# A change to a kernel

A Trainium2 kernel in Tile. Each change is traced through the code before it is run; then its result is given, and at the end why.

## The inputs

From the reference program:

~~~python
D_MODEL = 1024
BATCH = 1
SEQ = 1024
DEPTH = 1
CHUNK = 64
MEM_LEN = 256
CONV_DIM = D_MODEL
CONV_WIDTH = 3
SB_HEADS = 16
SB_HEAD_DIM = 64
SB_DIM = SB_HEADS * SB_HEAD_DIM
SB_BLOCK = 128
X_HEADS = 4
X_HEAD_DIM = 256
X_DIM = X_HEADS * X_HEAD_DIM
N_BRANCH = 3
D_FF = 4 * D_MODEL
EPS = 1e-6
IN_SPLITS = [CONV_DIM, CONV_DIM, CONV_DIM, SB_DIM, SB_DIM, SB_DIM, X_DIM, N_BRANCH * D_MODEL]
IN_COLS = int(sum(IN_SPLITS))
kernel_name = "hybrid_conv_stickbreaking_memxattn_block"
_drawn_inputs = setup_inputs
def setup_inputs(seed: int = 0) -> dict:
    key = jax.random.key(seed)
    ks = jax.random.split(key, 20)
    f32 = jnp.float32
    def nrm(k, shape, fan_in):
        return jax.random.normal(k, shape, f32) * (fan_in ** -0.5)
    def gain(k, shape):
        return 1.0 + 0.02 * jax.random.normal(k, shape, f32)
    L = DEPTH
    return {
        "x": jax.random.normal(ks[0], (BATCH, SEQ, D_MODEL), f32),
        "mem": jax.random.normal(ks[1], (BATCH, MEM_LEN, D_MODEL), f32),
        "g_mix": gain(ks[2], (L, D_MODEL)),
        "g_mem": gain(ks[3], (L, D_MODEL)),
        "w_in": nrm(ks[4], (L, D_MODEL, IN_COLS), D_MODEL),
        "conv_w": nrm(ks[5], (L, CONV_WIDTH, CONV_DIM), CONV_WIDTH),
        "w_conv_out": nrm(ks[6], (L, CONV_DIM, D_MODEL), CONV_DIM),
        "w_sb_out": nrm(ks[7], (L, SB_DIM, D_MODEL), SB_DIM),
        "q_norm_g": gain(ks[8], (L, X_HEAD_DIM)),
        "k_norm_g": gain(ks[9], (L, X_HEAD_DIM)),
        "w_mem_kv": nrm(ks[10], (L, D_MODEL, 2 * X_DIM), D_MODEL),
        "w_x_out": nrm(ks[11], (L, X_DIM, D_MODEL), X_DIM),
        "w_out": nrm(ks[12], (L, D_MODEL, D_MODEL), D_MODEL),
        "g_mlp": gain(ks[13], (L, D_MODEL)),
        "w_up": nrm(ks[14], (L, D_MODEL, D_FF), D_MODEL),
        "w_down": nrm(ks[15], (L, D_FF, D_MODEL), D_FF),
    }
def setup_inputs(seed=0):
    import zlib
    import numpy as np
    out = dict(_drawn_inputs(seed))
    spreads = {}
    factors = {'g_mix': 2.896, 'g_mem': 8.0, 'q_norm_g': 8.0, 'k_norm_g': 8.0, 'g_mlp': 12.154}
    for name, (base, spread) in spreads.items():
        noise = np.random.default_rng([zlib.crc32(name.encode()), seed]).standard_normal(out[name].shape)
        drawn = base * np.exp(spread * noise) if base else spread * noise
        out[name] = __import__('jax').numpy.asarray(drawn.astype(out[name].dtype))
    for name, factor in factors.items():
        out[name] = (out[name] * factor).astype(out[name].dtype)
    return out
~~~

## The kernel

This version passes the check below. Parts that the changes do not touch are left out, as marked.

~~~python
from contextlib import ExitStack
import numpy as np
import concourse.bass as bass
import concourse.tile as tile
from concourse import mybir
from concourse.masks import make_identity
from concourse._compat import with_exitstack
F32 = mybir.dt.float32
F32R = mybir.dt.float32r
AF = mybir.ActivationFunctionType
ALU = mybir.AluOpType
AX = mybir.AxisListType
P = 128
T = 1024
D = 1024
M = 256
KT = D // P
NPAIR = 8
NXH = 4
NM = M // P
# ... lines 21 to 23 left out
C_CONV, C_GMIX, C_GMEM, C_GMLP, C_GQ, C_GK, C_N = 0, 24, 32, 40, 48, 50, 52
CT_H, CT_B, CT_C, CT_Q, CT_K, CT_XQ, CT_G = 0, 8, 16, 24, 32, 48, 56
N_PAGES = 40
def f32v(ap):
    return ap.bitcast(F32)
@with_exitstack
def block_kernel(ctx, tc, x, mem, small, w_in, w_v, w_kv, w_co, w_so, w_xo, w_out, w_up, w_dn, out):
    nc = tc.nc
    const = ctx.enter_context(tc.tile_pool(name="const", bufs=1))
    rawp = ctx.enter_context(tc.tile_pool(name="rawp", bufs=4))
    whlp = ctx.enter_context(tc.tile_pool(name="whlp", bufs=3))
    pgp = ctx.enter_context(tc.tile_pool(name="pgp", bufs=N_PAGES))
    stp = ctx.enter_context(tc.tile_pool(name="stp", bufs=8))
    hpp = ctx.enter_context(tc.tile_pool(name="hpp", bufs=3))
    ps_d = ctx.enter_context(tc.tile_pool(name="ps_d", bufs=3, space=bass.MemoryType.PSUM))
    ps_z = ctx.enter_context(tc.tile_pool(name="ps_z", bufs=2, space=bass.MemoryType.PSUM))
    ps_t = ctx.enter_context(tc.tile_pool(name="ps_t", bufs=2, space=bass.MemoryType.PSUM))
    ps_o = ctx.enter_context(tc.tile_pool(name="ps_o", bufs=1, space=bass.MemoryType.PSUM))
    dram = ctx.enter_context(tc.tile_pool(name="dram", bufs=1, space=bass.MemoryType.DRAM))
    uid = [0]
    def nm(s):
        uid[0] += 1
        return f"{s}_{uid[0]}"
    def page(dt=F32R, shape=(P, 1024)):
        return pgp.tile(list(shape), dt, tag="pg", name=nm("pg"))
    def stat(n):
        return stp.tile([P, n], F32, tag=f"st{n}", name=nm("st"))
    def pd():
        return ps_d.tile([P, 512], F32, tag="d", name=nm("d"))
    def pz():
        return ps_z.tile([P, 512], F32, tag="z", name=nm("z"))
    def pt():
        return ps_t.tile([P, 512], F32, tag="t", name=nm("t"))
    def po():
        return ps_o.tile([P, 512], F32, tag="o", name=nm("o"))
    def load(src):
        raw = rawp.tile([P, 1024], F32, tag="raw", name=nm("raw"))
        nc.sync.dma_start(out=raw, in_=src)
        return raw
    pin = [True]
# ... lines 64 to 69 left out
    def halves(raw, paged=False):
        if paged:
            hl = (page(), page())
        else:
            w = whlp.tile([P, 2, 1024], F32R, tag="whl", name=nm("whl"))
            hl = (w[:, 0, :], w[:, 1, :])
        split_w(raw, hl)
        return hl
    def unit(src, paged=False):
        return halves(load(src), paged)
    def split(src, hi, lo, scale=None):
        if scale is None:
            nc.scalar.copy(hi, src)
            nc.vector.tensor_tensor(out=lo, in0=src, in1=f32v(hi), op=ALU.subtract)
        else:
            nc.scalar.activation(hi, src, AF.Copy, scale=scale)
            nc.vector.scalar_tensor_tensor(
                out=lo, in0=src, scalar=scale, in1=f32v(hi), op0=ALU.mult, op1=ALU.subtract
            )
    def mm3(ps, pairs):
        n = len(pairs)
        for i, ((ah, al), (bh, bl)) in enumerate(pairs):
# ... lines 92 to 94 left out
    def cut(hl, a, b):
        return (hl[0][:, a:b], hl[1][:, a:b])
    ident = const.tile([P, P], F32, name="ident")
    make_identity(nc, ident)
    sm = const.tile([P, C_N], F32, name="sm")
# ... lines 100 to 102 left out
    ones = const.tile([P, 1], F32, name="ones")
# ... lines 104 to 106 left out
    def rstd(ss, n, dim):
        a = stat(n)
        nc.vector.tensor_scalar(
            out=a, in0=ss, scalar1=1.0 / dim, scalar2=EPS, op0=ALU.mult, op1=ALU.add
        )
        r = stat(n)
        nc.gpsimd.tensor_tensor(out=r, in0=a, in1=mhalf[:, 0:n], op=ALU.pow)
        return r
    def normed(src):
        ss = stat(1)
        xn = page(F32)
        nc.scalar.activation(xn, src, AF.Square, accum_out=ss)
# ... lines 119 to 125 stand in the diff
            t = page(F32)
            nc.sync.dma_start(out=t, in_=src[r0 + i * P : r0 + (i + 1) * P, :])
            tiles.append(t)
        return tiles
    def norm_transpose(rows, dst, gcol):
        n = len(rows) * P
        for k in range(KT):
            tp = pt()
            for i, r in enumerate(rows):
                nc.tensor.transpose(tp[:, i * P : (i + 1) * P], r[:, k * P : (k + 1) * P], ident)
            hi, lo = dst(k)
            split(tp[:, 0:n], hi, lo, scale=sm[:, gcol + k : gcol + k + 1])
            yield
    def run(gen):
        for _ in gen:
            pass
    def chain(*gens):
        for g in gens:
            yield from g
    def fill(gen, n):
        for _ in range(n):
            next(gen, None)
    def weave(a, b, n=1):
        for _ in a:
            fill(b, n)
        run(b)
    def mm3_steps(ps, pairs, cuts=2):
        n = len(pairs)
        for i, ((ah, al), (bh, bl)) in enumerate(pairs):
            nc.tensor.matmul(ps, lhsT=ah, rhs=bh, start=i == 0, stop=False)
            nc.tensor.matmul(ps, lhsT=ah, rhs=bl, start=False, stop=False)
            nc.tensor.matmul(ps, lhsT=al, rhs=bh, start=False, stop=i == n - 1)
            if (i + 1) % (n // cuts) == 0:
                yield
# ... lines 160 to 166 stand in the diff
        got = []
# ... lines 168 to 217 stand in the diff
                ps,
                [
                    (cut(mem_t[k], i * P, (i + 1) * P), cut(us[k // 4], (k % 4) * 256, (k % 4) * 256 + 256))
                    for k in range(KT)
                ],
# ... lines 223 to 232 stand in the diff
        for h in range(NXH):
            nc.scalar.activation(
                junk[:, h * 256 : h * 256 + 256],
                kn[i][:, h * 256 : h * 256 + 256],
                AF.Square,
                accum_out=ss[:, h : h + 1],
            )
        r = rstd(ss, 4, 256)
        for h in range(NXH):
# ... lines 242 to 247 stand in the diff
    xrows = load_rows(x, 0, 4)
    mts = [normed(t) for t in mrows]
    mnt = [(page(), page()) for _ in range(2)]
    mem_t = [cut(mnt[k // 4], (k % 4) * M, (k % 4 + 1) * M) for k in range(KT)]
    kv_split(0)
    run(norm_transpose(mts, lambda k: mem_t[k], C_GMEM))
    kv_split(1)
    kv_load(2)
# ... lines 256 to 287 stand in the diff
            for d2 in range(2):
                for i in range(NM):
                    nc.tensor.transpose(
                        tp[:, d2 * M + i * P : d2 * M + (i + 1) * P],
                        kn[i][:, (2 * dp + d2) * P : (2 * dp + d2 + 1) * P],
                        ident,
                    )
            yield
            for d2 in range(2):
# ... lines 297 to 318 stand in the diff
        for tp2 in range(2):
            ps = pz()
            for t2 in range(2):
                t = 4 * th + 2 * tp2 + t2
                mm3(
                    ps[:, t2 * M : t2 * M + M],
                    [(cut(q[d2], t * P, (t + 1) * P), kx(h, d2)) for d2 in range(2)],
                )
            t0 = 4 * th + 2 * tp2
# ... lines 328 to 332 left out
            for t2 in range(2):
                nc.scalar.activation(
# ... lines 335 to 337 left out
                    scale=sc[:, t0 + t2 : t0 + t2 + 1],
# ... lines 339 to 346 left out
    def x_transpose(p):
        pT = (page(), page())
        for i in range(NM):
            tp = pt()
            for t4 in range(4):
                nc.tensor.transpose(tp[:, t4 * P : (t4 + 1) * P], p[:, t4, i * P : (i + 1) * P], ident)
            split(tp, pT[0][:, i * 512 : i * 512 + 512], pT[1][:, i * 512 : i * 512 + 512])
        return pT
    def x_values(h, th, pT):
        for d2 in range(2):
            ps = pd()
            c0 = h * 256 + d2 * P
            mm3(ps, [(cut(vx[i], c0, c0 + P), cut(pT, i * 512, i * 512 + 512)) for i in range(NM)])
            ob = hpp.tile([P, 512], F32, tag="hp", name=nm("ox"))
            nc.scalar.copy(ob, ps)
            nc.gpsimd.dma_start(out=o_scr[1][2 * h + d2][:, th * 512 : th * 512 + 512], in_=ob)
    def v_steps():
        us = [unit(w_v[0, kp], True) for kp in range(4)]
        for cg in range(2):
            un = []
            for j in range(8):
                if cg == 0 and j >= 4:
                    un.append(unit(w_v[1, j - 4], True))
                ps = pd()
                yield from mm3_steps(
# ... lines 372 to 378 stand in the diff
                    ],
                )
                vv = hpp.tile([P, 512], F32, tag="hp", name=nm("vv"))
                nc.scalar.copy(vv, ps)
                nc.gpsimd.dma_start(
# ... lines 384 to 412 stand in the diff
        w = unit(w_in[CT_K + p])
        for th in range(2):
            s = slice(th * 512, th * 512 + 512)
            def done(ps):
                nc.scalar.copy(ka[A, s], ps[A])
                nc.scalar.copy(kb[B, s], ps[B])
                nc.vector.tensor_tensor(out=la[A, s], in0=ps[A], in1=f32v(ka[A, s]), op=ALU.subtract)
                nc.vector.tensor_tensor(out=lb[B, s], in0=ps[B], in1=f32v(kb[B, s]), op=ALU.subtract)
            yield from project_steps(w, th, done)
        for t_, to, from_ in ((ka, B, A), (kb, A, B), (la, B, A), (lb, A, B)):
# ... lines 423 to 425 left out
        for th in range(2):
            s = slice(th * 512, th * 512 + 512)
            def done(ps):
                nc.scalar.copy(qa[A, s], ps[A])
                nc.scalar.copy(qb[B, s], ps[B])
                nc.vector.tensor_tensor(out=qa[B, s], in0=ps[A], in1=f32v(qa[A, s]), op=ALU.subtract)
                nc.vector.tensor_tensor(out=qb[A, s], in0=ps[B], in1=f32v(qb[B, s]), op=ALU.subtract)
            yield from project_steps(w, th, done)
        st.update(q=(qa, qb), k=(ka, kb), kl=(la, lb))
    def sb_v(p):
        raw = load(v_scr[p // 4][:, p % 4, :])
        v = []
        for jh in range(2):
            vt = page(F32R, (P, 4, 2, P))
            to = vt.rearrange("p j h e -> p (j h) e")
            src = raw[:, jh * 512 : jh * 512 + 512].rearrange("p (a e) -> p a e", a=8)
# ... lines 442 to 444 left out
    ROWS = ((A, B), (B, A))
    def sb_weights(st, hd, i):
        q, kh, kl = st["q"][hd], st["k"][hd], st["kl"][hd]
        W = (i + 1) * P
        be, eo = page(F32), page(F32)
# ... lines 450 to 458 left out
        for t_, fill_ in ((eo, 1.0), (be, 0.0)):
            nc.gpsimd.affine_select(
# ... lines 461 to 464 left out
                fill=fill_,
# ... lines 466 to 474 left out
    def sb_transpose(be, i, aT):
        tcol = slice((i % 2) * P, (i % 2) * P + P)
        for c in range(1 + (i >= 4)):
            n = min(4, i + 1 - 4 * c)
            tp = pt()
# ... lines 480 to 483 left out
            for j in range(0, n, 2):
                m_ = min(2, n - j)
                src = tp[:, j * P : (j + m_) * P].rearrange("p (j t) -> p j t", j=m_)
                dst = aT[2 * c + j // 2]
                split(src, dst[:, 0:m_, 0, tcol], dst[:, 0:m_, 1, tcol])
    def sb_values(st, hd, g, aT):
        rows, other = ROWS[hd]
# ... lines 491 to 502 left out
        tmp = hpp.tile([P, 512], F32, tag="hp", name=nm("tmp"))
# ... lines 504 to 508 left out
    def gate_steps(b, d):
        w = unit(w_in[CT_G + 8 * b + d])
        g = page(F32)
        for th in range(2):
            yield from project_steps(
                w,
                th,
# ... lines 516 to 522 stand in the diff
        w = unit(w_in[CT_H + c])
        for th in range(2):
            s = slice(th * 512, th * 512 + 512)
            yield from project_steps(w, th, lambda ps: nc.scalar.copy(ch[:, s], ps))
        w = unit(w_in[CT_C + c])
        for th in range(2):
            s = slice(th * 512, th * 512 + 512)
# ... lines 530 to 564 stand in the diff
        gens = [gate_steps(b, p) for b in range(3)]
        nfill = 12
        if p + 1 < NPAIR:
            gens.insert(2, sb_qk(p + 1, nxt))
            nfill += 8
        else:
            gens.append(conv_steps(0))
            nfill += 9
        more = chain(*gens)
        weight = [i + 4 for i in range(8)]
        total, seen, used = 2 * sum(weight), 0, 0
        for hd in range(2):
            aT = {}
            for i in range(8):
# ... lines 579 to 589 left out
                    todo.append((step[0] + 3, lambda st=st, hd=hd, g=i // 2, aT=aT: sb_values(st, hd, g, aT.pop(g))))
                seen += weight[i]
                goal = nfill * seen // total
                half = (goal - used + 1) // 2
                fill(more, half)
                todo.sort(key=lambda e: e[0])
                flush(0)
# ... lines 597 to 610 stand in the diff
    wo = []
    for b, wsrc in ((0, w_co), (1, w_so), (2, w_xo)):
        ob, ob_next = ob_next, []
        for d in range(KT):
            if b < 2:
                ob_next.append(unit(o_scr[b][d], True))
# ... lines 617 to 622 left out
            for th in range(2):
# ... lines 624 to 628 left out
                else:
                    nc.vector.tensor_tensor(out=g[:, s], in0=ps, in1=g[:, s], op=ALU.mult)
                    nc.vector.tensor_tensor(out=m[d][:, s], in0=m[d][:, s], in1=g[:, s], op=ALU.add)
                if b == 2:
                    t_ = page(F32R, (P, 2, 512))
                    mT[d, th] = (t_[:, 0, :], t_[:, 1, :])
# ... lines 635 to 711 stand in the diff
            wo.append(unit(w_out[ch, len(wo) - 4 * ch], True))
        for t in range(8):
            th, i = t // 4, t % 4
            if ch == 0:
                acc[t] = page(F32)
                nc.sync.dma_start(out=acc[t], in_=x[t * P : (t + 1) * P, :])
            ps = pd()
            steps = mm3_steps(
                ps,
                [
                    (cut(mT[k, th], i * P, (i + 1) * P), cut(wo[4 * ch + k // 2], (k % 2) * 512, (k % 2) * 512 + 512))
                    for k in range(KT)
                ],
# ... lines 725 to 731 stand in the diff
            run(steps)
            nc.vector.tensor_tensor(out=acc[t][:, s], in0=ps, in1=acc[t][:, s], op=ALU.add)
            if ch == 1:
# ... lines 735 to 804 stand in the diff
            vec(fc[:, 1, :], fc[:, 0, :], ALU.subtract, fa[:, 0, :])
            self.put("s1", fc[:, 0, :])
            self.put("s2", fc[:, 1, :])
            vec(fa[:, 1, :], fa[:, 0, :], ALU.subtract, fa[:, 1, :])
            self.put("s3", fa[:, 1, :])
            self.put("12", fb[:, 0, :])
            s4 = self.half()
            vec(s4, fb[:, 0, :], ALU.subtract, fc[:, 1, :])
# ... lines 813 to 864 stand in the diff
    blk, raws, fst, sec, tt = {}, {}, {}, {}, {}
    def block(q, kh, dh):
        got = []
        for kp in range(2):
            t_ = pair()
            nc.sync.dma_start(out=flat(t_), in_=w_dn[kh, dh, q, kp])
# ... lines 871 to 876 left out
        raws[n] = [
            load(f_scr[NAMES[j], q][:, 2 * kp : 2 * kp + 2, :].rearrange("p a b -> p (a b)")) for kp in range(2)
        ]
# ... lines 880 to 885 left out
    def prep(n, kp):
# ... lines 887 to 890 left out
        t_ = tt.get((q, kp))
        if j == 1:
            vec(flat(t_), flat(b[12]), ALU.subtract, flat(b[11]))
        elif j == 2:
            vec(flat(t_), flat(b[22]), ALU.subtract, flat(t_))
        elif j == 4:
            vec(flat(b[12]), flat(b[22]), ALU.subtract, flat(b[12]))
        elif j == 6:
# ... lines 899 to 905 stand in the diff
    prep(0, 1)
    for t in range(8):
        acc[t] = page(F32)
        nc.gpsimd.dma_start(out=acc[t], in_=x_scr[t])
    for n in range(PARTS):
        q, j = divmod(n, 7)
# ... lines 912 to 918 left out
        t0, dh = TO[j]
        s = slice(dh * 512, dh * 512 + 512)
        for i in range(4):
            chain_mm(
# ... lines 923 to 925 left out
                first=j in (0, 1, 5),
                last=j in (3, 5, 6),
# ... lines 928 to 933 left out
def _layout(i):
    def cols(w):
        return w.reshape(8, P, -1, P).transpose(2, 1, 0, 3).reshape(-1, P, 1024)
    def rows(w, cg, n=2):
# ... lines 938 to 941 left out
    w_in = a["w_in"][0]
# ... lines 943 to 962 left out
def kernel(**inputs):
# ... lines 964 to 967 left out
    for name, v in _layout(inputs).items():
        v = np.ascontiguousarray(v)
        arrays[f"in_{name}"] = v
        args.append(
            nc.dram_tensor(f"in_{name}", v.shape, mybir.dt.from_np(v.dtype), kind="ExternalInput").ap()
        )
    args.append(nc.dram_tensor("out_0", (T, D), F32, kind="ExternalOutput").ap())
# ... lines 975 to 978 left out
~~~

## The check

Each version is built for the chip and then run in the instruction-level simulator with its race detector on. The run must end, and the outputs must be finite and agree with the reference within bounds. A version can fail by a data race, a semaphore race, a deadlock, NaN or inf, wrong values, a read of memory that it has not written, or a refusal by the build. The simulator fills memory that was never written with NaN and refuses most reads of bytes that still belong to an earlier tile. Tile gives a tile its slot at its first write; tiles of one tag take their slots in the order in which the code first writes them, while other ready work may be reordered; a deadlock over slots is found when the kernel is built.

## Change 1, to the kernel above

~~~diff
--- before.py
+++ after.py
@@ -119,7 +119,6 @@
         r = rstd(ss, 1, D)
         nc.vector.tensor_scalar_mul(xn, src, r)
         return xn
-    hT = [None] * KT
     def load_rows(src, r0, n):
         tiles = []
         for i in range(n):
@@ -160,7 +159,7 @@
     def project_steps(w, th, done, cuts=2):
         ps = pd()
         yield from mm3_steps(
-            ps, [(cut(w, k * P, (k + 1) * P), cut(hT[k], th * 512, th * 512 + 512)) for k in range(KT)], cuts
+            ps, [(cut(w, k * P, (k + 1) * P), hx(k, th)) for k in range(KT)], cuts
         )
         done(ps)
     def project(w, th):
@@ -168,50 +167,206 @@
         for _ in project_steps(w, th, got.append):
             pass
         return got[0]
-    def x_dst(th):
-        def dst(k):
-            if hT[k] is None:
-                hT[k] = (page(), page())
-            return cut(hT[k], th * 512, th * 512 + 512)
-        return dst
-    xq_w = {}
-    def xq_half(h, st, d2, th, cuts=2):
-        if th == 0:
-            if (h, d2) not in xq_w:
-                xq_w[h, d2] = unit(w_in[CT_XQ + 2 * h + d2])
-            st["q"][d2] = (page(), page())
-            st["sq"][d2] = page(F32)
-        def done(ps):
-            s = slice(th * 512, th * 512 + 512)
-            nc.scalar.activation(st["sq"][d2][:, s], ps, AF.Square)
-            q = st["q"][d2]
-            split(ps, q[0][:, s], q[1][:, s], scale=sm[:, C_GQ + d2 : C_GQ + d2 + 1])
-            if d2 == 1:
-                sq = st["sq"]
-                nc.gpsimd.tensor_tensor(out=sq[0][:, s], in0=sq[0][:, s], in1=sq[1][:, s], op=ALU.add)
-        yield from project_steps(xq_w[h, d2], th, done, cuts)
-    def xq_scale(st):
-        sq = st["sq"]
-        pss = pt()
-        for t in range(8):
-            nc.tensor.matmul(
-                pss[:, t : t + 1], lhsT=sq[0][:, t * P : (t + 1) * P], rhs=ones, start=True, stop=True
-            )
-        r = rstd(pss[:, 0:8], 8, 256)
-        st["sc"], st["nsc"] = stat(8), stat(8)
-        nc.vector.tensor_scalar_mul(st["sc"], r, 1.0 / 16.0)
-        nc.vector.tensor_scalar_mul(st["nsc"], r, -1.0 / 16.0)
-    def xq_new():
-        return {"q": [None, None], "sq": [None, None]}
+    order = tc.keep_in_program_order
+    def vec(out, a, op, b):
+        order(nc.vector.tensor_tensor(out=out, in0=a, in1=b, op=op))
+    def act(out, in_, f=AF.Copy, **kw):
+        order(nc.scalar.activation(out, in_, f, **kw))
+    def flat(t):
+        return t.rearrange("p a b -> p (a b)")
+    def pair(dt=F32):
+        return page(dt, (P, 2, 512))
+    def split_o(src, hi, lo):
+        act(hi, src)
+        vec(lo, src, ALU.subtract, f32v(hi))
+    def split_pair(t):
+        hi, lo = pair(F32R), pair(F32R)
+        split_o(flat(t), flat(hi), flat(lo))
+        return [(hi[:, j, :], lo[:, j, :]) for j in range(2)]
+    def whl_pair(src):
+        w = whlp.tile([P, 2, 1024], F32R, tag="whl", name=nm("whl"))
+        split_o(src, w[:, 0, :], w[:, 1, :])
+        return [cut((w[:, 0, :], w[:, 1, :]), j * 512, j * 512 + 512) for j in range(2)]
+    def chain_mm(ps, a, b, first=False, last=False):
+        n = len(a)
+        for i, ((ah, al), (bh, bl)) in enumerate(zip(a, b)):
+            go = dict(skip_group_check=not first)
+            m_ = nc.tensor.matmul(ps, lhsT=ah, rhs=bh, start=first and i == 0, stop=False, **go)
+            if i == 0:
+                order(m_)
+            nc.tensor.matmul(ps, lhsT=ah, rhs=bl, start=False, stop=False, **go)
+            nc.tensor.matmul(ps, lhsT=al, rhs=bh, start=False, stop=i == n - 1, **go)
+    class Seconds:
+        def __init__(self, gcol, keep=None):
+            self.gcol, self.keep = gcol, keep
+            self.h = {n: [None] * 4 for n in ("11", "21", "12", "22", "t1", "t2", "t3", "t4")}
+            self.raw, self.new, self.p22 = [None] * 4, [None] * 4, None
+        def tile(self, rows, k, dst):
+            tp = pt()
+            for i, r in enumerate(rows):
+                nc.tensor.transpose(tp[:, i * P : (i + 1) * P], r[:, k * P : (k + 1) * P], ident)
+            nc.scalar.activation(dst, tp, AF.Copy, scale=sm[:, self.gcol + k : self.gcol + k + 1])
+        def first(self, rows):
+            for kk in range(4):
+                raw = self.raw[kk] = pair()
+                for j in range(2):
+                    self.tile(rows, kk + 4 * j, raw[:, j, :])
+                    yield
+                hi, lo = pair(F32R), pair(F32R)
+                split(flat(raw), flat(hi), flat(lo))
+                self.h["11"][kk], self.h["21"][kk] = ((hi[:, j, :], lo[:, j, :]) for j in range(2))
+        def second_a(self, rows, kk):
+            r0, r1, ta = self.raw[kk], pair(), pair()
+            for j in range(2):
+                self.tile(rows, kk + 4 * j, r1[:, j, :])
+            if self.keep:
+                nc.gpsimd.dma_start(out=self.keep[kk // 2][:, kk % 2, :], in_=r1[:, 0, :])
+            vec(ta[:, 0, :], r1[:, 0, :], ALU.subtract, r0[:, 0, :])
+            vec(ta[:, 1, :], r1[:, 1, :], ALU.subtract, ta[:, 0, :])
+            self.h["t1"][kk], self.h["t2"][kk] = split_pair(ta)
+            vec(r0[:, 0, :], r1[:, 1, :], ALU.subtract, r1[:, 0, :])
+            vec(r0[:, 1, :], r0[:, 1, :], ALU.subtract, ta[:, 1, :])
+            self.new[kk] = r1
+        def second_b(self, kk):
+            self.h["t3"][kk], self.h["t4"][kk] = split_pair(self.raw[kk])
+            if kk % 2 == 0:
+                self.p22 = pair(F32R), pair(F32R)
+            j = kk % 2
+            self.h["22"][kk] = tuple(t_[:, j, :] for t_ in self.p22)
+            split_o(self.new[kk][:, 1, :], *self.h["22"][kk])
+    def col4(w):
+        return [cut(w, kk * P, kk * P + P) for kk in range(4)]
+    class Unit:
+        def __init__(self, s1, s2, sec):
+            self.s1_, self.s2_, self.h = s1, s2, sec.h
+        def load(self):
+            self.r1 = load(self.s1_)
+            self.r2 = load(self.s2_)
+        def w1(self):
+            self.a11, self.a12 = whl_pair(self.r1)
+        def w2(self):
+            self.sa = pair()
+            a21, a22 = self.r2[:, 0:512], self.r2[:, 512:1024]
+            vec(self.sa[:, 1, :], a21, ALU.add, a22)
+            vec(self.sa[:, 0, :], self.sa[:, 1, :], ALU.subtract, self.r1[:, 0:512])
+            self.s2, self.s1 = whl_pair(flat(self.sa))
+        def w3(self):
+            sb = pair()
+            vec(sb[:, 0, :], self.r1[:, 0:512], ALU.subtract, self.r2[:, 0:512])
+            vec(sb[:, 1, :], self.r1[:, 512:1024], ALU.subtract, self.sa[:, 0, :])
+            self.s3, self.s4 = whl_pair(flat(sb))
+        def w4(self):
+            w = pair(F32R)
+            self.a22 = (w[:, 0, :], w[:, 1, :])
+            split_o(self.r2[:, 512:1024], *self.a22)
+        def half(self):
+            return hpp.tile([P, 512], F32, tag="hp", name=nm("xh"))
+        def p1(self):
+            self.a, self.x0 = pd(), self.half()
+            chain_mm(self.a, col4(self.a11), self.h["11"], first=True)
+            act(self.x0, self.a)
+        def p2(self):
+            c = pz()
+            chain_mm(c, col4(self.a12), self.h["21"], first=True, last=True)
+            vec(self.dst(0, 0), c, ALU.add, self.x0)
+            self.post(0, 0)
+        def p6(self):
+            chain_mm(self.a, col4(self.s2), self.h["t2"])
+            self.xu = pair()
+            act(self.xu[:, 0, :], self.a)
+        def p5(self):
+            self.c = pz()
+            chain_mm(self.c, col4(self.s1), self.h["t1"], first=True)
+            act(self.xu[:, 1, :], self.c)
+        def p7(self):
+            chain_mm(self.a, col4(self.s3), self.h["t3"])
+            vec(self.dst(1, 1), self.a, ALU.add, self.xu[:, 1, :])
+            self.post(1, 1)
+        def p3(self):
+            chain_mm(self.c, col4(self.s4), self.h["22"], last=True)
+            vec(self.dst(0, 1), self.c, ALU.add, self.xu[:, 0, :])
+            self.post(0, 1)
+        def p4(self):
+            chain_mm(self.a, col4(self.a22), self.h["t4"], last=True)
+            self.direct(self.a)
+        tiles = None
+        def dst(self, i, j):
+            if self.tiles is None:
+                self.tiles = [None, None]
+            if self.tiles[i] is None:
+                self.tiles[i] = pair()
+            return self.tiles[i][:, j, :]
+        def post(self, i, j):
+            pass
+        def direct(self, a):
+            act(self.dst(1, 0), a)
+        def fin(self):
+            pass
+    def drive(U, extra):
+        extra = iter(extra)
+        def ex():
+            next(extra, lambda: None)()
+        NU = len(U)
+        U[0].load()
+        U[1].load()
+        U[0].w1()
+        U[1].w1()
+        for u in range(2):
+            ex()
+            U[u].p1()
+            ex()
+            U[u].p2()
+            U[u].w2()
+        for u in range(2):
+            ex()
+            U[u].p6()
+            ex()
+            U[u].p5()
+        for u in range(NU):
+            un = U[u]
+            nx = U[u + 1] if u + 1 < NU else None
+            if u == 0:
+                un.w3()
+            if u < 2:
+                un.w4()
+            else:
+                un.p1()
+                U[u - 1].fin()
+                un.w3()
+                un.p2()
+                un.w4()
+            if u + 2 < NU:
+                U[u + 2].load()
+            if u >= 2:
+                un.p6()
+                un.p5()
+            if u >= 1 and nx:
+                nx.w1()
+            un.p7()
+            if u == 0:
+                nx.w3()
+            elif nx:
+                nx.w2()
+            un.p3()
+            un.p4()
+            if u == 0:
+                un.fin()
+        U[NU - 1].fin()
+    q_scr = [[dram.tile([P, 1024], F32, name=f"qscr_{h}_{d2}") for d2 in range(2)] for h in range(NXH)]
+    u_scr = [dram.tile([P, 1024], F32, name=f"uscr_{c}") for c in range(KT)]
+    kv_scr = [[dram.tile([P, 1024], F32, name=f"kvscr_{n}_{i}") for i in range(NM)] for n in range(2)]
+    h12_scr = [dram.tile([P, 2, 512], F32, name=f"h12scr_{i}") for i in range(2)]
+    sec_h = Seconds(C_GMIX, h12_scr)
+    def hx(k, th):
+        return sec_h.h[("11", "12", "21", "22")[2 * (k // 4) + th]][k % 4]
     kv_w = {}
     def kv_load(cg):
         kv_w[cg] = [load(w_kv[cg, kp]) for kp in range(2)]
     def kv_split(cg):
-        if cg not in kv_w:
-            kv_load(cg)
-        kv_w[cg] = [halves(r, True) for r in kv_w[cg]]
+        kv_w[cg] = [halves(r, kp == 1) for kp, r in enumerate(kv_w[cg])]
     def kv(cg):
         us = kv_w.pop(cg)
+        to = kn if cg < 4 else vr
         for i in range(NM):
             ps = pd()[:, 0:256]
             yield from mm3_steps(
@@ -223,10 +378,7 @@
                 4,
             )
             c0 = (cg % 4) * 256
-            if cg < 4:
-                nc.scalar.copy(kn[i][:, c0 : c0 + 256], ps)
-            else:
-                split(ps, vx[i][0][:, c0 : c0 + 256], vx[i][1][:, c0 : c0 + 256])
+            nc.scalar.copy(to[i][:, c0 : c0 + 256], ps)
     def k_norm(i):
         ss = stat(4)
         junk = page(F32)
@@ -242,6 +394,7 @@
             nc.vector.tensor_scalar_mul(
                 kn[i][:, h * 256 : h * 256 + 256], kn[i][:, h * 256 : h * 256 + 256], r[:, h : h + 1]
             )
+        nc.gpsimd.dma_start(out=kv_scr[0][i], in_=kn[i])
     mrows = load_rows(mem, 0, NM)
     kv_load(0)
     kv_load(1)
@@ -256,32 +409,104 @@
     kn = [page(F32) for _ in range(NM)]
     run(kv(0))
     rows0 = [normed(t) for t in xrows]
+    kv_load(3)
     run(kv(1))
-    xq_raw = [load(w_in[CT_XQ + d2]) for d2 in range(2)]
     xrows = load_rows(x, 512, 4)
     kv_split(2)
-    kv2 = kv(2)
-    for k, _ in enumerate(norm_transpose(rows0, x_dst(0), C_GMIX)):
-        fill(kv2, 1)
-        if k in (2, 5):
-            xq_w[0, k // 3] = halves(xq_raw[k // 3])
-    run(kv2)
-    st0 = xq_new()
-    run(xq_half(0, st0, 0, 0))
+    weave(sec_h.first(rows0), kv(2))
     kv_split(3)
+    kv_load(4)
     rows1 = [normed(t) for t in xrows]
-    run(xq_half(0, st0, 1, 0))
-    kv_split(4)
-    weave(norm_transpose(rows1, x_dst(1), C_GMIX), kv(3))
-    vx = [(page(), page()) for _ in range(NM)]
-    kv_split(5)
-    run(kv(4))
+    run(kv(3))
+    kv_load(5)
     for i in range(NM):
         k_norm(i)
-    run(xq_half(0, st0, 0, 1))
-    kv_split(6)
-    run(kv(5))
+    del kn
+    vr = [page(F32) for _ in range(NM)]
+    for kk in range(4):
+        kv_split(4 + kk)
+        steps = kv(4 + kk)
+        fill(steps, 4)
+        if kk + 6 < 8:
+            kv_load(kk + 6)
+        sec_h.second_a(rows1, kk)
+        run(steps)
+    for i in range(NM):
+        nc.gpsimd.dma_start(out=kv_scr[1][i], in_=vr[i])
+    pin[0] = False
+    class QUnit(Unit):
+        def __init__(self, h):
+            super().__init__(w_in[CT_XQ + 2 * h], w_in[CT_XQ + 2 * h + 1], sec_h)
+            self.to = q_scr[h]
+        def fin(self):
+            for i in range(2):
+                nc.gpsimd.dma_start(out=self.to[i], in_=flat(self.tiles[i]))
+    def tap(c, j):
+        return sm[:, C_CONV + 3 * c + j : C_CONV + 3 * c + j + 1]
+    def taps(c, prod, cv, act, stt):
+        act(cv, prod, AF.Copy, scale=tap(c, 2))
+        for j in (1, 2):
+            stt(
+                out=cv[:, j:1024],
+                in0=prod[:, 0 : 1024 - j],
+                scalar=tap(c, 2 - j),
+                in1=cv[:, j:1024],
+                op0=ALU.mult,
+                op1=ALU.add,
+            )
+    class HUnit(Unit):
+        def __init__(self, c):
+            super().__init__(w_in[CT_H + c], w_in[CT_H + c + 1], sec_h)
+    class CUnit(Unit):
+        def __init__(self, c, hu):
+            super().__init__(w_in[CT_C + c], w_in[CT_C + c + 1], sec_h)
+            self.c0, self.hu = c, hu
+        def fin(self):
+            self.cv = []
+            for i in range(2):
+                prod = flat(self.tiles[i])
+                vec(prod, prod, ALU.mult, flat(self.hu.tiles[i]))
+                cv = flat(self.hu.tiles[i])
+                taps(self.c0 + i, prod, cv, act, lambda **kw: order(nc.vector.scalar_tensor_tensor(**kw)))
+                self.cv.append(cv)
+            self.tiles = self.hu.tiles = None
+    class BUnit(Unit):
+        def __init__(self, c, cu):
+            super().__init__(w_in[CT_B + c], w_in[CT_B + c + 1], sec_h)
+            self.c0, self.cu = c, cu
+        def fin(self):
+            for i in range(2):
+                b = flat(self.tiles[i])
+                vec(b, b, ALU.mult, self.cu.cv[i])
+                nc.gpsimd.dma_start(out=u_scr[self.c0 + i], in_=b)
+            self.cu.cv = self.tiles = None
+    units = [QUnit(h) for h in range(NXH)]
+    for c in range(2, KT, 2):
+        hu = HUnit(c)
+        cu = CUnit(c, hu)
+        units += [hu, cu, BUnit(c, cu)]
+    drive(units, [lambda kk=kk: sec_h.second_b(kk) for kk in range(4)])
+    h12 = [load(t.rearrange("p a b -> p (a b)")) for t in h12_scr]
+    kn = [page(F32) for _ in range(NM)]
+    for i in range(NM):
+        nc.sync.dma_start(out=kn[i], in_=kv_scr[0][i])
+    for kk in range(4):
+        if kk % 2 == 0:
+            p12 = pair(F32R), pair(F32R)
+        j = kk % 2
+        sec_h.h["12"][kk] = tuple(t_[:, j, :] for t_ in p12)
+        split_o(h12[kk // 2][:, j * 512 : j * 512 + 512], *sec_h.h["12"][kk])
+    o_scr = [
+        [dram.tile([P, 1024], F32, name=f"oscr_{b}_{k}") for k in range(KT)] for b in range(2)
+    ]
+    g_scr = [
+        [dram.tile([P, 1024], F32, name=f"gscr_{b}_{k}") for k in range(KT)] for b in range(3)
+    ]
+    v_scr = [dram.tile([P, 4, 1024], F32, name=f"vscr_{c}") for c in range(2)]
     kx_t = [(page(), page()) for _ in range(2)]
+    def kx(h, d2):
+        dt_ = 2 * h + d2
+        return cut(kx_t[dt_ // 4], (dt_ % 4) * M, (dt_ % 4 + 1) * M)
     def k_transpose():
         for dp in range(4):
             tp = pt()
@@ -297,22 +522,28 @@
                 hi, lo = kx(dp, d2)
                 split(tp[:, d2 * M : d2 * M + M], hi, lo, scale=sm[:, C_GK + d2 : C_GK + d2 + 1])
             yield
-    def kx(h, d2):
-        dt_ = 2 * h + d2
-        return cut(kx_t[dt_ // 4], (dt_ % 4) * M, (dt_ % 4 + 1) * M)
-    weave(k_transpose(), xq_half(0, st0, 1, 1, 8))
-    kv_split(7)
-    run(kv(6))
-    xq_scale(st0)
-    run(kv(7))
-    pin[0] = False
-    o_scr = [
-        [dram.tile([P, 1024], F32, name=f"oscr_{b}_{k}") for k in range(KT)] for b in range(2)
-    ]
-    g_scr = [
-        [dram.tile([P, 1024], F32, name=f"gscr_{b}_{k}") for k in range(KT)] for b in range(3)
-    ]
-    v_scr = [dram.tile([P, 4, 1024], F32, name=f"vscr_{c}") for c in range(2)]
+    def xq_load(h):
+        return {"raw": [load(q_scr[h][d2]) for d2 in range(2)]}
+    def xq_split(st):
+        st["q"] = [(page(), page()) for _ in range(2)]
+        sq = [page(F32) for _ in range(2)]
+        for d2 in range(2):
+            raw = st["raw"][d2]
+            nc.scalar.activation(sq[d2], raw, AF.Square)
+            split(raw, *st["q"][d2], scale=sm[:, C_GQ + d2 : C_GQ + d2 + 1])
+        nc.gpsimd.tensor_tensor(out=sq[0], in0=sq[0], in1=sq[1], op=ALU.add)
+        st["sq"] = sq[0]
+    def xq_scale(st):
+        sq = st["sq"]
+        pss = pt()
+        for t in range(8):
+            nc.tensor.matmul(
+                pss[:, t : t + 1], lhsT=sq[:, t * P : (t + 1) * P], rhs=ones, start=True, stop=True
+            )
+        r = rstd(pss[:, 0:8], 8, 256)
+        st["sc"], st["nsc"] = stat(8), stat(8)
+        nc.vector.tensor_scalar_mul(st["sc"], r, 1.0 / 16.0)
+        nc.vector.tensor_scalar_mul(st["nsc"], r, -1.0 / 16.0)
     def x_scores(h, st, th):
         q, sc, nsc = st["q"], st["sc"], st["nsc"]
         p = page(F32, (P, 4, M))
@@ -372,7 +603,7 @@
                     ps,
                     [
                         (
-                            cut(hT[k], j * P, (j + 1) * P),
+                            cut(hx(k, j // 4), (j % 4) * P, (j % 4) * P + P),
                             cut(us[k // 2], (k % 2) * 512, (k % 2) * 512 + 512),
                         )
                         for k in range(KT)
@@ -384,29 +615,6 @@
                     out=v_scr[cg][:, :, j * P : (j + 1) * P], in_=vv.rearrange("p (a e) -> p a e", a=4)
                 )
             us = un
-    vgen = v_steps()
-    for h in range(NXH):
-        if h + 1 < NXH:
-            st1 = xq_new()
-            more = chain(*(xq_half(h + 1, st1, d2, th) for d2 in range(2) for th in range(2)))
-        else:
-            st1, more = None, vgen
-        p0 = x_scores(h, st0, 0)
-        fill(more, 2)
-        p1 = x_scores(h, st0, 1)
-        fill(more, 2)
-        t0 = x_transpose(p0)
-        fill(more, 1)
-        x_values(h, 0, t0)
-        fill(more, 1)
-        t1 = x_transpose(p1)
-        fill(more, 2)
-        if st1:
-            run(more)
-            xq_scale(st1)
-        x_values(h, 1, t1)
-        st0 = st1
-    run(vgen)
     A, B = slice(0, 64), slice(64, 128)
     def sb_qk(p, st):
         ka, kb, la, lb = page(), page(), page(), page()
@@ -516,7 +724,7 @@
                 lambda ps: nc.scalar.activation(g[:, th * 512 : th * 512 + 512], ps, AF.Sigmoid),
             )
         nc.gpsimd.dma_start(out=g_scr[b][d], in_=g)
-    u = []
+    u0 = []
     def conv_steps(c):
         prod = page(F32)
         ch = page(F32)
@@ -530,35 +738,58 @@
             yield from project_steps(
                 w, th, lambda ps: nc.vector.tensor_tensor(out=prod[:, s], in0=ps, in1=ch[:, s], op=ALU.mult)
             )
-        cv = page(F32)
-        def tap(j):
-            return sm[:, C_CONV + 3 * c + j : C_CONV + 3 * c + j + 1]
-        nc.scalar.activation(cv, prod, AF.Copy, scale=tap(2))
-        for j in (1, 2):
-            nc.vector.scalar_tensor_tensor(
-                out=cv[:, j:1024],
-                in0=prod[:, 0 : 1024 - j],
-                scalar=tap(2 - j),
-                in1=cv[:, j:1024],
-                op0=ALU.mult,
-                op1=ALU.add,
-            )
+        cv = ch
+        taps(c, prod, cv, nc.scalar.activation, nc.vector.scalar_tensor_tensor)
         w = unit(w_in[CT_B + c])
-        hl = (page(), page())
+        if c == 0:
+            u0.append((page(), page()))
         for th in range(2):
             s = slice(th * 512, th * 512 + 512)
             def done(ps):
                 nc.vector.tensor_tensor(out=cv[:, s], in0=ps, in1=cv[:, s], op=ALU.mult)
-                split(cv[:, s], hl[0][:, s], hl[1][:, s])
+                if c == 0:
+                    split(cv[:, s], u0[0][0][:, s], u0[0][1][:, s])
+                else:
+                    nc.gpsimd.dma_start(out=u_scr[c][:, s], in_=cv[:, s])
             yield from project_steps(w, th, done)
-        u.append(hl)
     nxt = {}
-    run(sb_qk(0, nxt))
+    vgen = v_steps()
+    fill(vgen, 12)
+    st0 = xq_load(0)
+    vr = [load(kv_scr[1][i]) for i in range(NM)]
+    weave(k_transpose(), vgen)
+    vx = [halves(r, True) for r in vr]
+    xq_split(st0)
+    more = chain(sb_qk(0, nxt), conv_steps(1))
+    fill(more, 1)
+    xq_scale(st0)
+    st1 = None
+    for h in range(NXH):
+        if h + 1 < NXH:
+            st1 = xq_load(h + 1)
+        p0 = x_scores(h, st0, 0)
+        fill(more, 1)
+        p1 = x_scores(h, st0, 1)
+        fill(more, 1)
+        t0 = x_transpose(p0)
+        fill(more, 1)
+        x_values(h, 0, t0)
+        if h + 1 < NXH:
+            xq_split(st1)
+        fill(more, 1)
+        t1 = x_transpose(p1)
+        fill(more, 1)
+        if h + 1 < NXH:
+            xq_scale(st1)
+        x_values(h, 1, t1)
+        st0 = st1
+    run(more)
     todo = []
     def flush(n):
         while todo and todo[0][0] <= step[0] - n:
             todo.pop(0)[1]()
     step = [0]
+    u = []
     for p in range(NPAIR):
         st, nxt = nxt, {}
         st.update(p=p)
@@ -597,14 +828,17 @@
                 fill(more, goal - used - half)
                 used = goal
                 step[0] += 1
+                if p == NPAIR - 1 and hd == 1 and i in (3, 5, 6, 7):
+                    u.append(unit(u_scr[1 + len(u)], True))
         if p + 1 < NPAIR:
             run(more)
     while todo:
         todo.pop(0)[1]()
         fill(more, 1)
+    while len(u) < KT - 1:
+        u.append(unit(u_scr[1 + len(u)], True))
     run(more)
-    for c in range(1, KT):
-        run(conv_steps(c))
+    u = u0 + u
     m = []
     mT = {}
     ob_next = u
@@ -635,77 +869,13 @@
                     split(m[d][:, s], t_[:, 0, :], t_[:, 1, :])
     acc = [None] * 8
     rows = []
+    sec_f = Seconds(C_GMLP)
     x_scr = [dram.tile([P, 1024], F32, name=f"xscr_{t}") for t in range(8)]
     f_scr = {
         (n, q): dram.tile([P, 4, 512], F32, name=f"fscr_{n}_{q}")
         for n in ("11", "12", "22", "s1", "s2", "s3", "s4")
         for q in range(NQ)
     }
-    order = tc.keep_in_program_order
-    def vec(out, a, op, b):
-        order(nc.vector.tensor_tensor(out=out, in0=a, in1=b, op=op))
-    def act(out, in_, f=AF.Copy, **kw):
-        order(nc.scalar.activation(out, in_, f, **kw))
-    def flat(t):
-        return t.rearrange("p a b -> p (a b)")
-    def pair(dt=F32):
-        return page(dt, (P, 2, 512))
-    def split_o(src, hi, lo):
-        act(hi, src)
-        vec(lo, src, ALU.subtract, f32v(hi))
-    def split_pair(t):
-        hi, lo = pair(F32R), pair(F32R)
-        split_o(flat(t), flat(hi), flat(lo))
-        return [(hi[:, j, :], lo[:, j, :]) for j in range(2)]
-    def whl_pair(src):
-        w = whlp.tile([P, 2, 1024], F32R, tag="whl", name=nm("whl"))
-        split_o(src, w[:, 0, :], w[:, 1, :])
-        return [cut((w[:, 0, :], w[:, 1, :]), j * 512, j * 512 + 512) for j in range(2)]
-    def chain_mm(ps, a, b, first=False, last=False):
-        n = len(a)
-        for i, ((ah, al), (bh, bl)) in enumerate(zip(a, b)):
-            go = dict(skip_group_check=not first)
-            m_ = nc.tensor.matmul(ps, lhsT=ah, rhs=bh, start=first and i == 0, stop=False, **go)
-            if i == 0:
-                order(m_)
-            nc.tensor.matmul(ps, lhsT=ah, rhs=bl, start=False, stop=False, **go)
-            nc.tensor.matmul(ps, lhsT=al, rhs=bh, start=False, stop=i == n - 1, **go)
-    h2 = {n: [None] * 4 for n in ("11", "21", "22", "t1", "t2", "t3", "t4")}
-    h2_raw = [None] * 4
-    def h2_tile(rows, k, dst):
-        tp = pt()
-        for i, r in enumerate(rows):
-            nc.tensor.transpose(tp[:, i * P : (i + 1) * P], r[:, k * P : (k + 1) * P], ident)
-        nc.scalar.activation(dst, tp, AF.Copy, scale=sm[:, C_GMLP + k : C_GMLP + k + 1])
-    def h2_first(rows):
-        for kk in range(4):
-            h2_raw[kk] = pair()
-            for j in range(2):
-                h2_tile(rows, kk + 4 * j, h2_raw[kk][:, j, :])
-                yield
-            hi, lo = pair(F32R), pair(F32R)
-            split(flat(h2_raw[kk]), flat(hi), flat(lo))
-            h2["11"][kk], h2["21"][kk] = ((hi[:, j, :], lo[:, j, :]) for j in range(2))
-    h2_new = [None] * 4
-    h2_t12 = [None] * 4
-    def h2_second_a(rows, kk):
-        r0, r1, ta = h2_raw[kk], pair(), pair()
-        for j in range(2):
-            h2_tile(rows, kk + 4 * j, r1[:, j, :])
-        vec(ta[:, 0, :], r1[:, 0, :], ALU.subtract, r0[:, 0, :])
-        vec(ta[:, 1, :], r1[:, 1, :], ALU.subtract, ta[:, 0, :])
-        h2["t1"][kk], h2["t2"][kk] = split_pair(ta)
-        vec(r0[:, 0, :], r1[:, 1, :], ALU.subtract, r1[:, 0, :])
-        vec(r0[:, 1, :], r0[:, 1, :], ALU.subtract, ta[:, 1, :])
-        h2_new[kk] = r1
-    h2_22 = [None] * 2
-    def h2_second_b(kk):
-        h2["t3"][kk], h2["t4"][kk] = split_pair(h2_raw[kk])
-        if kk % 2 == 0:
-            h2_22[:] = pair(F32R), pair(F32R)
-        j = kk % 2
-        h2["22"][kk] = tuple(t_[:, j, :] for t_ in h2_22)
-        split_o(h2_new[kk][:, 1, :], *h2["22"][kk])
     for ch in range(2):
         s = slice(ch * 512, ch * 512 + 512)
         while len(wo) < 4 * ch + 4:
@@ -725,7 +895,7 @@
                 4,
             )
             if ch == 1 and t == 5:
-                more = h2_first(rows[0:4])
+                more = sec_f.first(rows[0:4])
             if ch == 1 and t >= 5:
                 for _ in steps:
                     fill(more, 1)
@@ -735,70 +905,20 @@
                 rows.append(normed(acc[t]))
                 nc.gpsimd.dma_start(out=x_scr[t], in_=acc[t])
     run(more)
-    def col4(w):
-        return [cut(w, kk * P, kk * P + P) for kk in range(4)]
-    class Unit:
+    class FUnit(Unit):
         def __init__(self, u):
+            super().__init__(w_up[u], w_up[16 + u], sec_f)
             self.u = u
-        def load(self, both=True):
-            self.r1 = load(w_up[self.u])
-            if both:
-                self.r2 = load(w_up[16 + self.u])
-        def w1(self):
-            self.a11, self.a12 = whl_pair(self.r1)
-        def w2(self):
-            self.sa = pair()
-            a21, a22 = self.r2[:, 0:512], self.r2[:, 512:1024]
-            vec(self.sa[:, 1, :], a21, ALU.add, a22)
-            vec(self.sa[:, 0, :], self.sa[:, 1, :], ALU.subtract, self.r1[:, 0:512])
-            self.s2, self.s1 = whl_pair(flat(self.sa))
-        def w3(self):
-            sb = pair()
-            vec(sb[:, 0, :], self.r1[:, 0:512], ALU.subtract, self.r2[:, 0:512])
-            vec(sb[:, 1, :], self.r1[:, 512:1024], ALU.subtract, self.sa[:, 0, :])
-            self.s3, self.s4 = whl_pair(flat(sb))
-        def w4(self):
-            w = pair(F32R)
-            self.a22 = (w[:, 0, :], w[:, 1, :])
-            split_o(self.r2[:, 512:1024], *self.a22)
-        def relu2(self, t_):
+        def post(self, i, j):
+            t_ = self.dst(i, j)
             act(t_, t_, AF.Relu)
             act(t_, t_, AF.Square)
-        def half(self):
-            return hpp.tile([P, 512], F32, tag="hp", name=nm("xh"))
-        def p1(self, bank):
-            self.a, self.x0 = bank(), self.half()
-            chain_mm(self.a, col4(self.a11), h2["11"], first=True)
-            act(self.x0, self.a)
-        def p2(self):
-            self.fa = pair()
-            c = pz()
-            chain_mm(c, col4(self.a12), h2["21"], first=True, last=True)
-            vec(self.fa[:, 0, :], c, ALU.add, self.x0)
-            self.relu2(self.fa[:, 0, :])
-        def p6(self):
-            chain_mm(self.a, col4(self.s2), h2["t2"])
-            self.xu = pair()
-            act(self.xu[:, 0, :], self.a)
-        def p5(self):
-            self.c = pz()
-            chain_mm(self.c, col4(self.s1), h2["t1"], first=True)
-            act(self.xu[:, 1, :], self.c)
-        def p7(self):
-            self.fb = pair()
-            chain_mm(self.a, col4(self.s3), h2["t3"])
-            vec(self.fb[:, 1, :], self.a, ALU.add, self.xu[:, 1, :])
-            self.relu2(self.fb[:, 1, :])
-        def p3(self):
-            chain_mm(self.c, col4(self.s4), h2["22"], last=True)
-            vec(self.fa[:, 1, :], self.c, ALU.add, self.xu[:, 0, :])
-            self.relu2(self.fa[:, 1, :])
-        def p4(self):
-            chain_mm(self.a, col4(self.a22), h2["t4"], last=True)
-            act(self.fb[:, 0, :], self.a, AF.Relu)
-            act(self.fb[:, 0, :], self.fb[:, 0, :], AF.Square)
-        def sums(self):
-            fa, fb, fc = self.fa, self.fb, pair()
+        def direct(self, a):
+            t_ = self.dst(1, 0)
+            act(t_, a, AF.Relu)
+            act(t_, t_, AF.Square)
+        def fin(self):
+            (fa, fb), fc = self.tiles, pair()
             self.put("11", fa[:, 0, :])
             self.put("22", fb[:, 1, :])
             vec(fc[:, 0, :], fa[:, 1, :], ALU.add, fb[:, 1, :])
@@ -813,52 +933,12 @@
             self.put("s4", s4)
         def put(self, n, t_):
             nc.gpsimd.dma_start(out=f_scr[n, self.u // 4][:, self.u % 4, :], in_=t_)
-    NU = 16
-    U = [Unit(u) for u in range(NU)]
     late = rows[4:8]
-    U[0].load()
-    U[1].load()
-    U[0].w1()
-    U[1].w1()
-    for u in range(2):
-        h2_second_a(late, 2 * u)
-        U[u].p1(pd)
-        h2_second_a(late, 2 * u + 1)
-        U[u].p2()
-        U[u].w2()
-    for u in range(2):
-        h2_second_b(2 * u)
-        U[u].p6()
-        h2_second_b(2 * u + 1)
-        U[u].p5()
-    for u in range(NU):
-        un = U[u]
-        nx = U[u + 1] if u + 1 < NU else None
-        if u < 2:
-            un.w3()
-            un.w4()
-        else:
-            un.p1(pd)
-            U[u - 1].sums()
-            un.w3()
-            un.p2()
-            un.w4()
-        if u >= 1 and u + 1 < NU or u == 0:
-            if u + 2 < NU:
-                U[u + 2].load()
-        if u >= 2:
-            un.p6()
-            un.p5()
-        if u >= 1 and nx:
-            nx.w1()
-        un.p7()
-        if u >= 1 and nx:
-            nx.w2()
-        un.p3()
-        un.p4()
-        if u == 0:
-            un.sums()
-    U[NU - 1].sums()
+    drive(
+        [FUnit(u) for u in range(16)],
+        [lambda kk=kk: sec_f.second_a(late, kk) for kk in range(4)]
+        + [lambda kk=kk: sec_f.second_b(kk) for kk in range(4)],
+    )
     NAMES = ("11", "s1", "s2", "s4", "s3", "12", "22")
     TO = ((0, 0), (4, 1), (0, 1), (0, 1), (4, 1), (0, 0), (4, 0))
     PARTS = 7 * NQ
@@ -899,7 +979,7 @@
             vec(flat(t_), flat(b[21]), ALU.subtract, flat(t_))
         src = {0: b.get(11), 1: t_, 2: t_, 3: b.get(22), 4: b.get(12), 5: b.get(21), 6: t_}[j]
         sec.setdefault(n, []).extend(split_pair(src))
-        fst.setdefault(n, []).extend(whl_pair(raws[n][kp]))
+        fst.setdefault(n, []).extend(whl_pair(raws[n][kp]) if kp == 0 else split_pair(raws[n][kp].rearrange("p (a b) -> p a b", a=2)))
     fetch(0)
     fetch(1)
     prep(0, 0)
~~~

### Trace

1. Hunks in order.
- `hT` removed; `project_steps` reads `hx(k, th)`.
- Large hunk: `xq_half`, `x_dst` go; `Seconds`, `Unit`, `drive` and the ordered helpers move up; new DRAM `q_scr`, `u_scr`, `kv_scr`, `h12_scr`; `kv_split` puts `kp == 0` in tag `whl`, `kp == 1` in `pg`.
- `kv` copies into `kn` or `vr`; `k_norm` spills `kn[i]`.
- Prologue reordered; `del kn`; 13 units through `drive`; reloads of `h12`, `kn`.
- `xq_load`, `xq_split`, `xq_scale` on tags `raw`, `pg`, bank `t`.
- `v_steps` index; attention loop moved behind `conv_steps`; `cv = ch`; `u_scr` reloads.
- MLP rebuilt on `FUnit`; `prep` uses `split_pair` for `kp == 1`.

2. Name `kn`. After `del kn`, `kv(4..7)` evaluates `to = kn if cg < 4 else vr`, which touches only `vr`. `kn` is rebound before `k_transpose` runs. No name error.

3. `hx`. Index `2 * (k // 4) + th`: k=0,th=0 gives "11" (first rows, k=kk); k=0,th=1 "12"; k=5,th=0 "21"[1]; k=7,th=1 "22"[3]. "12" is `r1[:, 0, :]`, spilled to `keep[kk // 2][:, kk % 2, :]` and read back at `j * 512`, the same order; it is set before `v_steps` first runs. "22" comes from `second_b`. The four extras are consumed in the first loop of `drive`, so t3, t4 and "22" exist before `p7`, `p3`, `p4`; t1, t2 were set by `second_a` earlier.

4. Algebra of a unit. `chain_mm(c, col4(a12), h["21"])`: `a12` is columns 512:1024 of `r1`, which under the old `cut(w, k * P, ...)` are k=4..7. So `r1`, `r2` are two output tiles. `dst(0,0)` = P1+P2, `dst(0,1)` = P5+P3+(P1+P6), `dst(1,1)` = P1+P6+P7+P5, `dst(1,0)` = P1+P6+P7+P4 with t4 = B21−T2, T2 = B22−T1. These are the four blocks, tile i holding output c+i over both halves of the tokens. Indices: `CT_H + c`, c = 2,4,6 and c+1 cover 2..7; `conv_steps(1)` writes `u_scr[1]`; c=0 stays in `u0`. All of `u_scr[1..7]` is written before the reload, and `u_scr[0]` is never read.

5. `fin` order. `U[0].fin()` at u=0, `U[u-1].fin()` for u≥2, the last after the loop. `CUnit.fin` (U[5]) runs at u=6, `BUnit.fin` (U[6]) at u=7, so `cu.cv` exists. `prod` is the C tile and `cv` the H tile, dead after the multiply; `cv[:, j:1024]` is in place at equal addresses and `prod` is a different tile. The same holds for `cv = ch` in `conv_steps`.

6. Tag `raw`, 4 slots, prologue. Loads kv0 (2), kv1 (2); kv2 waits on split 0, kv3 on split 1, kv4 is written after `kv_split(2)`, kv5 after `kv_split(3)`, kv6 after split 4, kv7 after split 5. Each load follows the split that frees it. The second `xrows` loads, `load_rows(x, 512, 4)`, sit on the sync queue behind kv3, whose slots are already released by `kv_split(1)`.

7. Tag `raw`, later. In `drive`, `U[2].load()` needs U0's two slots; `w3`, `w4` of U0 precede it. At u=1, `w4` frees `r2` of U1 and `nx.w3()` at u=0 freed `r1`. `h12` loads follow `drive`. `v_steps`: 12 fills are j=0..5, loading `w_v[1,0..1]`, each split at once. Then `xq_load(0)` holds 2 and `vr` holds 2: all four. `weave(k_transpose(), vgen)` next resumes `vgen` at j=6, which calls `unit(w_v[1, 2], True)`: a fifth `raw` tile.

8. Can that fifth tile get a slot? It needs one of the four released. Their readers are `vx = [halves(r, True) for r in vr]` and `xq_split(st0)`, written after the weave. These readers write tiles of tag `pg`, and tiles of one tag are first written in code order. The split of `w_v[1,2]` writes two `pg` pages earlier in the code than the pages of `vx` and of `st["q"]`, `sq`. Check of the count: `mm3_steps` with 8 pairs and cuts=2 yields after i=3 and i=7, two yields per j. Twelve fills end at the second yield of j=5 in cg=0. `un.append` runs for j=4,5 so far; j=6,7 remain. Step 7 stands.

9. The four held tiles. `xq_load(0)` returns `load(q_scr[0][d2])` for d2=0,1; `vr = [load(kv_scr[1][i]) for i in range(NM)]` with NM=2. `rawp` has `bufs=4`, one tag. All four are first written before the `w_v[1,2]` tile, by the order within tag `raw`.

10. Every reader of the four. `vr[i]`: only `split_w` into `(page(), page())`; its body is left out, but `hl` are `pg` pages and its results go there. `st["raw"][d2]`: `activation(sq[d2], raw, AF.Square)`, a first write of `pg` page `sq[d2]`, and `split(raw, *st["q"][d2], ...)`, first writes of `pg` pages. No reader avoids tag `pg`. A slot is released only after all accessors finish.

11. The cycle. Load of `w_v[1,2]` waits for a `raw` slot; the slot waits for `halves(vr)` or `xq_split`; those first-write `pg` pages, which come after the pages that `halves(load(w_v[1,2]), True)` first-writes; that write reads the load. `w_v[1,3]` at j=7 repeats it. The weave ends with `run(b)`, so all of `vgen` stands before `vx` in the code. Nothing printed breaks the ring, and a deadlock over slots is found when the kernel is built.

12. Compare the head loop. `xq_load(h + 1)` holds 2 slots until `xq_split(st1)`; fills in between use `unit(...)` with 2 free `raw` slots, released at once by the split into tag `whl`. No ring there, which isolates step 11 as the only place with four held.

13. Tag `whl`, 3 slots, in `drive`. U0.w1, U1.w1, U0.w2 take three; U1.w2 reuses U0.w1 after `p1`, `p2`. U0.w3 reuses U1.w1's; at u=0 `nx.w3()` takes U0.w2's, freed by `p6`, `p5`; at u=1 `nx.w1()` has U1.w2's slot or U0.w3's, both read out; `nx.w2()` likewise. Closed by the order of `p7`, `p3`.

14. Tag `pg`, 40 slots. In `drive` `sec_h` holds 8 + 8 + 8 + 4 = 28 pages; units add `sa`, `sb`, `a22`, `xu` and up to six result tiles. That is close to 40; a shortfall would also be a slot deadlock.

15. PSUM and operands. `self.a` in `d` and `self.c` in `z` are separate banks; mid-group reads are ordered by Tile, and the Trainium skill, PSUM — Partial Sum Buffer, allows a synchronised read of a partial sum. New `vec` calls take at most one PSUM input. New DMAs are F32 to F32 from SBUF. `split_pair(raws...)` flattens a contiguous view. No pool grew.

16. Weighing. Values and indices close in steps 3 to 5, and no unwritten read was found. The ring of step 11 holds on every schedule and is met at build, before any run. A tight `pg` count would give the same class. The forecast is a deadlock over `raw` and `pg` slots at `weave(k_transpose(), vgen)`.

Verdict before the run: it deadlocks (chance of passing: 10 in 100).

### Result

The version deadlocked.

~~~text
DeadlockException: Deadlock detected!
Tile t_439_2959 (needed by I-2960, InstMatmult from kernel.py::515) is waiting for a slot of tag 't' of pool 'ps_t' (bufs=2); all of that tag's slots are held by t_427_2873, t_433_2916.
Tile raw_429_2881 (needed by I-2882, InstDMACopy from kernel.py::61) is waiting for a slot of tag 'raw' of pool 'rawp' (bufs=4); all of that tag's slots are held by raw_423_2865, raw_424_2867, raw_425_2869, raw_426_2871.
Tile d_448_3064 (needed by I-3065, InstMatmult from kernel.py::154) is waiting for a slot of tag 'd' of pool 'ps_d' (bufs=3); all of that tag's slots are held by d_441_2967, d_444_3004, d_446_3036.
If the tiles on a line above must be live at the same time, raise bufs= for their tag or give some of them another tag.
  line 1055, in kernel: with tile.TileContext(nc) as tc:
~~~

## Trying a fix

Step 11 found it. `raw_429_2881` is the tile of `w_v[1,2]`; `raw_423_2865` to `raw_426_2871` are the four of step 9. The `t` and `d` lines are likely consequences. A repair must split `w_v[1,2]` and `w_v[1,3]` before those four loads.

~~~diff
--- before.py
+++ after.py
@@ -755,5 +755,5 @@
     nxt = {}
     vgen = v_steps()
-    fill(vgen, 12)
+    fill(vgen, 16)
     st0 = xq_load(0)
     vr = [load(kv_scr[1][i]) for i in range(NM)]
~~~

Each `j` yields twice, so 16 fills finish `cg == 0`, including both late `unit` calls. The weave then loads no `raw` tile. At those calls `pg` holds 16 `hx` pages, 2 of `kn`, 8 of `us` and at most 8 of `un`: 34 of 40, and `us` is read out before `kx_t` is written. The head loop comes to about 40 pages, and the last pair adds `u` units beside left-out tiles, so a hidden `pg` ring is the main risk. Chance of passing: 66 in 100.

The patched version passed the check.

The run confirms that finishing `cg == 0` first removes the ring, and that no hidden `pg` ring stops the build; no chip ran it. The patch cures the fault for the check and keeps the change's reloads. It moves four `vgen` steps above the four loads and the weave; `k_transpose` yields eight times, so eight later `vgen` steps are still woven with it. "A repair must split" is false: building `vx` above the weave would also free two slots, untested. The exact `pg` counts stay unproven.

## Why change 1 failed

The deciding rule comes from the check's description, not from a skill page: tiles of one tag are first written in the order in which the code writes them. So a slot whose readers first-write later `pg` pages cannot serve a load whose split first-writes earlier ones.

Before the change no `raw` tile was held across `vgen`: the head loop's `xq_half` took its weights by `unit`, which splits its load at once, and `kv` split `vx` straight from PSUM.

On a chip. The build stops while the instructions are being ordered, so no program exists and nothing reaches a chip.

The trace in hindsight. Step 11 decided it, on the counts of steps 8 to 10.

False steps:
- Step 12, "the only place with four held": `kv_load(0)` with `kv_load(1)`, and `U[0].load()` with `U[1].load()`, also hold four, but the readers of the slots that the next loads take stand before those loads: `kv_split(0)` before `kv_load(2)`, and `w3` and `w4` of `U[0]` before `U[2].load()`.
- Step 14, "up to six result tiles": four in code order, since `U[u - 1].fin()` precedes `un.p2()`.
- Step 15, "No pool grew": `dram` gains 8 + 8 + 4 + 2 = 22 tiles. Its "from SBUF" is false for the new reloads, such as `load(q_scr[h][d2])`, which read DRAM.

Step 10 rested on the left-out body of `split_w`. The `pg` doubt of step 14 is settled for the build: the patched version keeps the same `drive` and passes.

To carry over. When loads are hoisted ahead of a half-consumed generator, count its yields to see which loads of the same tag remain. If the hoisted tiles fill `bufs` and their readers first-write a tag that a remaining load's consumer writes earlier in the code, the build deadlocks.
